# A change to a kernel

A Trainium2 kernel in raw Bass. Each change is traced through the code before it is run; then its result is given, and at the end why.

## The inputs

From the reference program:

~~~python
D_MODEL = 1024
BATCH = 1
SEQ = 2048
DEPTH = 1
DEC_BATCH = 8
DEC_SEQ = 8
PAST_LEN = 4096
PAGE_SIZE = 128
HEAD_DIM = 64
ATTN_WIDTH = D_MODEL // 2
N_HEADS = ATTN_WIDTH // HEAD_DIM
N_KV_HEADS = 2
Q_PER_KV = N_HEADS // N_KV_HEADS
KV_WIDTH = N_KV_HEADS * HEAD_DIM
N_IDX_HEADS = 4
IDX_DIM = 64
TOPK_MAX = 256
Q_BLOCK = 128
ROPE_THETA = 10000.0
SSM_WIDTH = D_MODEL - ATTN_WIDTH
SSM_GROUP = 16
N_SSM_GROUPS = SSM_WIDTH // SSM_GROUP
SSM_STATE = 64
DT_MIN = 1e-3
DT_MAX = 1e-1
D_FF = 4 * D_MODEL
RMS_EPS = 1e-6
NEG = -1e30
OFF_Q = 0
OFF_K = OFF_Q + ATTN_WIDTH
OFF_V = OFF_K + KV_WIDTH
OFF_QI = OFF_V + KV_WIDTH
OFF_KI = OFF_QI + N_IDX_HEADS * IDX_DIM
OFF_WI = OFF_KI + IDX_DIM
OFF_U = OFF_WI + N_IDX_HEADS
IN_WIDTH = OFF_U + SSM_WIDTH
kernel_name = 'hymba_dsa_s5_decoder_step'
~~~

The reference program's inputs, by name, type and shape:

~~~text
x_prompt: float32 [1, 2048, 1024]
x_sample: float32 [8, 8, 1024]
cache_k: float32 [1, 320, 128, 2, 64]
cache_v: float32 [1, 320, 128, 2, 64]
cache_kidx: float32 [1, 320, 128, 64]
state_ssm_re: float32 [1, 8, 32, 64]
state_ssm_im: float32 [1, 8, 32, 64]
page_table: int32 [8, 32]
norm_mix_pre: float32 [1, 1024]
w_in: float32 [1, 1024, 1604]
lambda_re: float32 [1, 32, 64]
lambda_im: float32 [1, 32, 64]
log_dt: float32 [1, 32]
b_re: float32 [1, 32, 64, 16]
b_im: float32 [1, 32, 64, 16]
c_re: float32 [1, 32, 16, 64]
c_im: float32 [1, 32, 16, 64]
d_skip: float32 [1, 512]
w_glu: float32 [1, 512, 512]
b_glu: float32 [1, 512]
w_out: float32 [1, 1024, 1024]
norm_mix_post: float32 [1, 1024]
norm_ffn_pre: float32 [1, 1024]
w_up: float32 [1, 1024, 4096]
w_down: float32 [1, 4096, 1024]
norm_ffn_post: float32 [1, 1024]
~~~

## The kernel

This version passes the check below. Parts that the changes do not touch are left out, as marked.

~~~python
from contextlib import ExitStack
import numpy as np
import concourse.bass as bass
from concourse import mybir
from concourse.alu_op_type import AluOpType as ALU
ACT = mybir.ActivationFunctionType
AX = mybir.AxisListType
F32 = mybir.dt.float32
F32R = mybir.dt.float32r
I32 = mybir.dt.int32
BF16 = mybir.dt.bfloat16
I8 = mybir.dt.int8
P = 128
D = 1024
KD = D // P
SEQ = 2048
NPT = SEQ // P
NT = NPT + 1
NTOK = NT * P
DECB, DECT = 8, 8
NS = DECB * DECT
# ... lines 22 to 24 left out
HD = 64
# ... lines 26 to 37 left out
EPS = 1e-6
NEG = -1e30
def inverse_root(dve, y, mean, root, tmp, step, done):
    dve.reciprocal(y, root).then_inc(step, 1)
    dve.wait_ge(step, done + 1)
    dve.tensor_tensor(tmp, y, y, ALU.mult).then_inc(step, 1)
    dve.wait_ge(step, done + 2)
    dve.tensor_tensor(tmp, tmp, mean, ALU.mult).then_inc(step, 1)
    dve.wait_ge(step, done + 3)
    dve.tensor_scalar(tmp, tmp, -0.5, 1.5, ALU.mult, ALU.add).then_inc(step, 1)
    dve.wait_ge(step, done + 4)
    return dve.tensor_tensor(y, y, tmp, ALU.mult)
def project_inputs(nc, A, ident, out_ok, stored):
    with ExitStack() as ctx:
        sb = lambda n, s, d=F32: ctx.enter_context(nc.sbuf_tensor(n + "_sb1", s, d))
        sem = lambda n: ctx.enter_context(nc.semaphore(n))
        R = {n: sb(n, s) for n, s in (("kiT", [P, NTOK]), ("V", [P, NT, P]), ("wi", [P, NT, NIH]))}
# ... lines 55 to 64 left out
        ssum = sb("ssum", [P, NT])
# ... lines 66 to 69 left out
        newton = newton_s[:]
# ... lines 71 to 87 left out
        sum_ok, rs_mid, rs_ok = sem("sum_ok"), sem("rs_mid"), sem("rs_ok")
        mean_ok, root_ok = sem("mean_ok"), sem("root_ok")
# ... lines 90 to 96 left out
        with nc.Block() as block:
# ... lines 98 to 125 left out
            def _(sp):
# ... lines 127 to 155 left out
            def _(act):
# ... lines 157 to 166 left out
                def evacuate(t):
# ... lines 168 to 174 left out
                    for j, (a, b) in enumerate(BANKS):
                        act.wait_ge(proj_ok, 4 * t + j + 1)
                        act.activation(pr[:, t % 2, a:b], pp[j][:, 0:b - a], ACT.Copy,
                                       scale=rstd[:, t:t + 1]).then_inc(pr_ok, 1)
# ... lines 179 to 203 left out
            def _(dve):
                def low_part(t):
# ... lines 206 to 208 left out
                    mean, root, y = mean_sq[:, t:t + 1], rms[:, t:t + 1], rstd[:, t:t + 1]
# ... lines 210 to 256 left out
            def _(pool):
# ... lines 258 to 275 left out
            def _(pe):
# ... lines 277 to 319 left out
        with nc.Block() as block:
            @block.gpsimd
            def _(pool):
                pool.sem_clear(range(min(s.num for s in spent), max(s.num for s in spent) + 1))
class Count:
# ... lines 325 to 329 left out
    def wait(self):
        self.eng.wait_ge(self.sem, self.n)
# ... lines 332 to 344 left out
def state_space(nc, A, ident, fin_st, keys_pool):
# ... lines 346 to 353 left out
    U8, W, Y, GL = 16, 40, 72, 104
    with ExitStack() as ctx:
        sb = lambda n, s, d=F32: ctx.enter_context(nc.sbuf_tensor(n + "_sb2", s, d))
        sem = lambda n: ctx.enter_context(nc.semaphore(n))
# ... lines 358 to 392 left out
        tab_ok, ur_ok, h_ok, y_st, z_ld = sem("tab_ok"), sem("ur_ok"), sem("h_ok"), sem("y_st"), sem("z_ld")
# ... lines 394 to 402 left out
        with nc.Block() as block:
# ... lines 404 to 411 left out
            def _(sp):
# ... lines 413 to 457 left out
            def _(pool):
# ... lines 459 to 462 left out
            def _(act):
# ... lines 464 to 499 left out
            def _(dve):
# ... lines 501 to 646 left out
            def _(pe):
# ... lines 648 to 676 left out
                pe.wait_ge(bank_free, W)
# ... lines 678 to 702 left out
        with nc.Block() as block:
            @block.gpsimd
            def _(pool):
                pool.sem_clear(range(min(s.num for s in spent), max(s.num for s in spent) + 1))
def blend(nc, A, ident):
    NG, NU, KQ = 4, DFF // P, 2
    ND = NU // KQ
    RING = 3
    nt = lambda g: 4 + (g == NG - 1)
# ... lines 712 to 739 left out
    PPC, NC, NK, NPAIR = KC // PAGE, PAST // KC, PAST + DECT, DECB // 2
# ... lines 741 to 744 left out
        for r in range(NPAIR):
            out += [(("SS", r, c), 1.5) for c in range(NC + 2)] + [(("SE", r), 3.0)]
            out += [(("SV", r, c), 1.5) for c in range(NC + 3)] + [(("SO", r, k), 1.0) for k in range(3)]
        return out
# ... lines 749 to 771 stand in the diff
        for u, c in main:
            out.append(u)
            a += c
            while i < len(side) and b + side[i][1] / 2 <= share * a / whole:
# ... lines 776 to 778 left out
        return out + [u for u, _ in side[i:]]
    samples, first_side = sample_units(), select_units(0) + attend_units(0)
    plan = [u for u, _ in first_side[:2]] + [("SQ",)] + [u for u, _ in first_side[2:14]]
    plan += merge(first_side[14:], samples[1:]) + [("B",)]
    late = [u for s in range(1, 4) for u in select_units(s) + attend_units(s)]
    plan += merge([u for g in range(NG - 1) for u in feed_units(g)], late)
    ended = []
    plan += [u for u, _ in ended + feed_units(NG - 1)] + [("Z",)]
    place = {u: n for n, u in enumerate(plan)}
# ... lines 788 to 794 stand in the diff
    feats_at = {u: [] for u in feed}
    for g in range(NG):
        if g == 0:
            splits_at["B",] += [("wo", 0, 0, k) for k in range(8)]
            feats_at["B",] += [(0, 0), (0, 1)]
        else:
            at = [("D", g - 1, ND - 2, 2), ("D", g - 1, ND - 2, 3), ("D", g - 1, ND - 1, 0), ("D", g - 1, ND - 1, 1)]
            for k in range(8):
                splits_at[at[k // 2]].append(("wo", g, 0, k))
            feats_at["D", g - 1, ND - 1, 2].append((g, 0))
            feats_at["D", g - 1, ND - 1, 3].append((g, 1))
        for i in range(2, nt(g)):
            feats_at["W", g, 0, i - 2].append((g, i))
        splits_at["W", g, 1, 0] += [("wo", g, 1, k) for k in range(8)]
        splits_at["W", g, 1, 1].append(("u", g, 0))
        splits_at["W", g, 1, 2].append(("u", g, 1))
        splits_at["U", g, 1].append(("u", g, 2))
        splits_at["U", g, 2].append(("u", g, 3))
        for m in range(ND - 2):
# ... lines 814 to 818 left out
        splits_at["D", g, ND - 2, 0].append(("d", g, NU - 2))
        splits_at["D", g, ND - 2, 1].append(("d", g, NU - 1))
    splits = [x for u in feed for x in splits_at[u]]
    split_no = {x: n + 1 for n, x in enumerate(splits)}
    feats = [x for u in feed for x in feats_at[u]]
    feat_no = {x: 2 * n for n, x in enumerate(feats)}
    def stream(g):
        out = [("u", g, j) for j in range(4)]
        for m in range(ND - 2):
            out += [("d", g, 2 * m), ("d", g, 2 * m + 1), ("u", g, 2 * m + 4), ("u", g, 2 * m + 5)]
        return out + [("d", g, c) for c in range(NU - 4, NU)]
    slot_of, turn_of, behind_of, loads_at = {}, {}, {}, {u: [] for u in feed}
    at_split = {x: u for u in feed for x in splits_at[u]}
    holder = {}
    for g in range(NG):
        for x in [("wo", g, h, k) for h in range(2) for k in range(8)] + stream(g):
# ... lines 835 to 841 left out
            where = max((feed.index(at_split[o]) for o in old), default=0)
            if x == ("u", g, 3):
                where = feed.index(("N", g, nt(g) - 1))
            loads_at[feed[where]].append(x)
            for s in mine:
                holder[s] = x
    bank_no, freed_by, n_free = {}, [], {"act": 0, "dve": 0}
    def fill(key, engine):
        bank_no[key] = len(freed_by)
# ... lines 851 to 857 stand in the diff
    for u in feed:
        if u[0] == "W":
            fill(u, "act")
        elif u[0] == "N":
# ... lines 862 to 864 left out
            for b in range(1 + (u[1] == NG - 1)):
                fill((*u, b), "act")
                n_hid += 1
                hid_no[*u, b] = n_hid
# ... lines 869 to 875 stand in the diff
                add_no[key] = n_add
            adds_of[u[1]] = n_add
    full_at = lambda key: bank_no[key] + 1
    nb = lambda g: 1 + (g == NG - 1)
    all_up = lambda g, j: full_at(("U", g, j, nb(g) - 1))
    all_down = lambda g, m: full_at(("D", g, m, 1, nt(g) - 1))
# ... lines 882 to 894 stand in the diff
        for t in ts:
            for h, u in pieces(t):
                n += 1
                piece_no[t, h, u] = n
# ... lines 899 to 926 left out
    m_d = nc.dram_tensor("m_d", (NPT, P, SEQ), BF16).ap()
    with ExitStack() as ctx:
# ... lines 929 to 932 left out
        R = {n: ctx.enter_context(nc.sbuf_tensor(n + "_sb", s, F32)) for n, s in (
            ("kT_s", [P, NS]), ("kiT", [P, NTOK]), ("V", [P, NPT, P]), ("wi", [P, NT, NIH]))}
# ... lines 935 to 937 left out
        at = [base]
# ... lines 939 to 943 left out
        X = [place_at(f"x_{n}", [P, KD, 512], F32R) for n in ("hi", "lo")]
        H = place_at("h", [P, 8 * 512], F32R)
        DN = place_at("dn", [P, 8 * 512], F32R)
        UP = place_at("up", [P, 4 * D], F32R)
# ... lines 948 to 951 left out
        gbuf = place_at("gbuf", [P, D])
        xs = place_at("xs", [P, D])
        assert at[0] <= base + MAIN
        ssum, mean, root, rs = (place_at(n, [P, n_stat]) for n in ("ssum", "mean", "root", "rs"))
        newton = place_at("newton", [P, 8])
        side = at[0] + (-at[0] % 64)
        at[0] = side
# ... lines 959 to 966 left out
        at[0] = side
# ... lines 968 to 978 left out
        at[0] = side
        XS = [place_at(f"xs_{n}", [P, KD, NS], F32R) for n in ("hi", "lo")]
# ... lines 981 to 986 left out
        at[0] = base
# ... lines 988 to 990 left out
        at[0] = base
# ... lines 992 to 1009 left out
        acc = lambda i: acc4[:, i, :] if i < 4 else accs[:]
# ... lines 1011 to 1024 left out
        g_pre = raw[:, 3, :]
        x_in = lambda i: (xs[:] if i % 2 else part[:].rearrange("p a n -> p (a n)"))
        f_in = xs[:].rearrange("p (s k q) -> p s k q", s=2, q=P)
        junk = hr[:].rearrange("p a n -> p (a n)")
# ... lines 1029 to 1032 left out
        def split_after(x):
            kind, g = x[0], x[1]
# ... lines 1035 to 1043 left out
        sem = lambda n: ctx.enter_context(nc.semaphore(n + "_b"))
# ... lines 1045 to 1050 left out
        raw_ld, wo_ld = [sem(f"raw_ld{i}_") for i in range(4)], [sem(f"wo_ld{i}_") for i in range(8)]
        hi_ok, lo_ok, ring_full, free_act, free_dve = (sem(x) for x in ("hi_ok", "lo_ok", "ring_full", "free_act", "free_dve"))
# ... lines 1053 to 1055 left out
        ss_ok, mean_ok, root_ok, rs_ok, newt = (sem(x) for x in ("ss_ok", "mean_ok", "root_ok", "rs_ok", "newt"))
        mixn_ok, res_ok, xn_ok, x_hi_ok, yn_ok, y_ok = (sem(x) for x in ("mixn_ok", "res_ok", "xn_ok", "x_hi_ok", "yn_ok", "y_ok"))
        x_ld, gp_ld, gb_ld, x2_ld = [sem("x_ld0_"), sem("x_ld1_")], sem("gp_ld"), sem("gb_ld"), sem("x2_ld")
        x2_st, y_st = [sem(f"x2_st{i}_") for i in range(5)], [sem(f"y_st{i}_") for i in range(5)]
# ... lines 1060 to 1066 left out
        spt_ld, ss_ld, kic_ld, kv_ld = sem("spt_ld"), sem("ss_ld"), [sem(f"kic_ld{i}_") for i in range(3)], [[sem(f"kv_ld{i}_{b}_") for i in range(SLOTS)] for b in range(2)]
# ... lines 1068 to 1073 left out
        wait = lambda eng, s, v: eng.wait_ge(s, v) if v > 0 else None
        def summed(eng, key):
            if sum_by[key] == "dve":
                eng.wait_ge(free_dve, freed_by[bank_no[key]][1])
            elif key[2] == 0:
                eng.wait_ge(free_act, freed_by[bank_no[key]][1])
            else:
                eng.wait_ge(add_pool, add_no[key])
# ... lines 1082 to 1109 left out
        with nc.Block() as block:
            @block.sync
            def _(sp):
                def load(x):
                    wait(sp, lo_ok, behind_of[x])
                    kind, g = x[0], x[1]
                    if kind == "wo":
                        src = A["w_out"][x[3], :, 512 * x[2]:512 * x[2] + 512]
                        sp.dma_start(raw_of(x), src).then_inc(wo_ld[slot_of[x]], 16)
                    else:
                        if x[2] == 3 and kind == "u":
                            sp.wait_ge(xn_ok, last_tile(g))
                        sp.dma_start(raw_of(x), A["w_up" if kind == "u" else "w_down"][x[2]]).then_inc(raw_ld[slot_of[x]], 16)
                def load_features(g, i):
                    t = tile0(g) + i
                    sp.wait_ge(aT_st[t % 2], 16 * (t // 2 + 1)) if t < NPT else sp.wait_ge(aT_st[1], 16 * (NPT // 2))
                    if i == 0:
                        wait(sp, res_ok, tile0(g))
                    for k, name in enumerate(("a_d", "so_d")):
                        wait(sp, f_lo, feat_no[g, i] + k - 1)
                        sp.dma_start(f_in[:, k], A[name][t]).then_inc(f_ld[k], 16)
                def load_x(g, i):
                    t = tile0(g) + i
                    if i == 0:
                        wait(sp, add_pool, adds_of[g - 1] if g else 0)
                    elif i == 1:
                        sp.wait_ge(f_lo, 2 * last_tile(g))
                    else:
                        sp.wait_ge(res_ok, t - 1)
                    sp.dma_start(x_in(i), A["x_all"][t * P:(t + 1) * P, :]).then_inc(x_ld[i % 2], 16)
                def feed_part(u):
                    kind, g = u[0], u[1] if len(u) > 1 else 0
                    if kind == "B":
# ... lines 1143 to 1145 left out
                    if kind == "B":
                        load_features(0, 0)
                    for f, i in feats_at[u]:
                        if i + 1 < nt(f):
                            load_features(f, i + 1)
                    if kind == "D" and (u[2], u[3]) == (ND - 2, 0) and g + 1 < NG:
                        load_features(g + 1, 0)
                    if kind == "W" and u[2:] == (1, 0):
                        wait(sp, yn_ok, tile0(g))
                        sp.dma_start(gbuf[:], A["g_post"]).then_inc(gb_ld, 16)
                        load_x(g, 0)
# ... lines 1157 to 1183 stand in the diff
                        sp.wait_ge(s_full, n_index[t])
                    sp.dma_start(qi[:, n % 2], A["qi_d"][t]).then_inc(qi_ld[n % 2], 16)
                n_index, seen = {}, []
                for ts in SELECT:
# ... lines 1188 to 1190 left out
                def load_query(t, kv):
                    if t:
                        sp.wait_ge(sc_full, score_no[t - 1, QPK * kv + QPK - 1, banks(t - 1) - 1] + 1)
                    rows = slice(HD * kv, HD * kv + HD)
# ... lines 1195 to 1251 left out
                sp.dma_start(R["V"][:], A["V_d"][:, 0:NPT]).then_inc(kv_res, 16)
# ... lines 1253 to 1259 left out
                for u in plan:
                    if u[0] in SAMPLE:
                        sample_loads(sp, 0, u)
                        if u == ("SO", NPAIR - 1, 2):
                            sp.wait_ge(aTs_ok, 4 * NPAIR)
                            sp.dma_start(A["a_d"][NPT], aTs[:]).then_inc(aTs_st, 16)
# ... lines 1266 to 1277 left out
                    elif u[0] == "Z":
                        for i in range(5):
                            sp.wait_ge(y_st[i], 16 * (NG if i < 4 else 1))
# ... lines 1281 to 1283 left out
            def _(pe):
# ... lines 1285 to 1321 left out
                def go_down(g, m, r):
# ... lines 1323 to 1326 left out
                    for h, i in down_banks(g)[2 * r:2 * r + 2]:
                        x = bank(("D", g, m, h, i))
                        tok, col = (slice(i * P, (i + 1) * P) if i < 4 else slice(0, P)), slice(512 * h, 512 * h + 512)
# ... lines 1330 to 1395 left out
                def sample_index(c):
                    rows = slice(HD * (c % 2), HD * (c % 2) + HD)
                    if c <= NC:
# ... lines 1399 to 1403 left out
                        for k in range(2):
                            for b in range(4 * k, 4 * k + 4):
                                src = kic[rows, (c // 2) % 3, b, :] if c < NC else R["kiT"][rows, SEQ + b * DECT:SEQ + (b + 1) * DECT]
# ... lines 1407 to 1409 left out
                    if c:
# ... lines 1411 to 1414 left out
                        wait(pe, wt_ok, w)
# ... lines 1416 to 1418 left out
                def sample_scores(r, c):
# ... lines 1420 to 1431 left out
                    wait(pe, ss_free, n - 1)
# ... lines 1433 to 1466 left out
                def sample_part(u):
                    if u[0] == "SQ":
                        pe.wait_ge(dup_ok, 32)
                        for h in range(NIH):
                            mm = pe.transpose(ring[2][:, h * NS:(h + 1) * NS], qid[:, h].rearrange("p k d -> p (k d)"), ident[0:NS, 0:NS])
# ... lines 1472 to 1482 left out
                for u in plan:
# ... lines 1484 to 1491 left out
                    elif u[0] == "W":
                        project_out(*u[1:])
                    elif u[0] == "N":
# ... lines 1495 to 1500 left out
            def _(act):
                def split(x):
                    s = slot_of[x]
                    act.wait_ge((wo_ld if x[0] == "wo" else raw_ld)[s], 16 * turn_of[x])
                    wait(act, ring_full, split_after(x))
                    if x[0] == "u" and x[2] < 2 and x[1]:
                        act.wait_ge(y_ok, tile0(x[1]))
                    act.activation(split_of(x)[0], raw_of(x), ACT.Copy).then_inc(hi_ok, 1)
                def feature(g, i):
                    wait(act, ring_full, all_down(g - 1, ND - 2 if i < 2 else ND - 1) if g else 0)
                    n = feat_no[g, i]
# ... lines 1512 to 1524 stand in the diff
                    kind = u[0]
                    if kind == "W":
                        g, h, i = u[1:]
                        act.wait_ge(ring_full, full_at(u))
                        wait(act, y_st[i], 16 * g if i < 4 else 0)
                        act.activation(acc(i)[:, 512 * h:512 * h + 512], ring[bank_no[u] % RING][:], ACT.Copy).then_inc(free_act, 1)
                    elif kind == "N":
                        g, i = u[1:]
                        for b in range(2):
                            act.wait_ge(ring_full, full_at((*u, b)))
                            x = ring[bank_no[*u, b] % RING][:].rearrange("p (a q) -> p a q", a=4)
                            dst = X[0][:, 4 * b:4 * b + 4, i * P:(i + 1) * P] if i < 4 else XS[0][:, 4 * b:4 * b + 4, :]
                            act.activation(dst, x[:, :, 0:P if i < 4 else NS], ACT.Copy).then_inc(x_hi_ok, 1)
                    elif kind == "U":
                        g, j = u[1:]
                        for b in range(nb(g)):
                            act.wait_ge(ring_full, full_at((*u, b)))
                            wait(act, h_lo_ok, hid_done(g, j - 2) if j >= 2 else hid_done(g - 1, NU - 1) if g else 0)
                            s, w = (hr, 512) if b == 0 else (hrs, NS)
                            act.activation(s[:, j % 2, :], ring[bank_no[*u, b] % RING][:, 0:w], ACT.Relu).then_inc(free_act, 1)
                    elif kind == "D":
                        g, m, r = u[1:]
                        for h, i in down_banks(g)[2 * r:2 * r + 2]:
                            key = ("D", g, m, h, i)
                            if sum_by[key] != "act":
                                continue
                            act.wait_ge(ring_full, full_at(key))
                            if m == 0:
                                dst = acc(i)[:, 512 * h:512 * h + 512]
                            else:
                                dst = part[:, add_no[key] % 2, :]
                                wait(act, add_pool, add_no[key] - 2)
                            act.activation(dst, ring[bank_no[key] % RING][:], ACT.Copy).then_inc(free_act, 1)
                def behind_late(u):
# ... lines 1559 to 1561 left out
                    for b in range(nb(g)):
                        act.wait_ge(sq_ok, hid_no[*u, b])
                        m = j // 2
                        wait(act, ring_full, all_down(g, m - 2) if m >= 2 else full_at(("W", g, 1, nt(g) - 1)))
                        s, w = (hr, 512) if b == 0 else (hrs, NS)
                        act.activation(hid(j, b)[0][:, 0:w], s[:, j % 2, :], ACT.Copy).then_inc(h_hi_ok, 1)
                def feed_part(u):
                    kind, g = u[0], u[1] if len(u) > 1 else 0
                    behind(before[u])
                    for x in splits_at[u]:
                        split(x)
# ... lines 1573 to 1598 stand in the diff
                        act.wait_ge(causal_ok, n + 1)
                    act.wait_ge(trial_ok, UPPER * n + i + 1)
                    act.activation(junk_a[:, 0:width(t)], score[:, n % 3, 0:width(t)], ACT.Sign, bias=trial[:, 0:1].bitcast(F32),
                                   accum_out=count[:, 0:1]).then_inc(count_ok, 1)
                def select_part(s, p, k):
# ... lines 1604 to 1606 left out
                    if p < len(ts) and k % piece_step(p) == 0 and k // piece_step(p) < len(pieces(ts[p])):
# ... lines 1608 to 1610 left out
                        wait(act, comb_ok, r - 2)
# ... lines 1612 to 1616 left out
                def keep_output(t):
                    n = turn_no["o", t]
                    wait(act, aT_st[t % 2], 16 * (t // 2))
                    act.wait_ge(tr_full, n + 1)
                    act.activation(aT[:, t % 2], tr[n % 2][:].rearrange("p (f q) -> p f q", q=P), ACT.Copy).then_inc(tr_free, 1)
                def keep_prob(t, h, b):
                    i, j = turn_no["p", t, h, b], prob_no[t, h, b]
                    wait(act, pT_used, j - 2)
# ... lines 1625 to 1628 left out
                def raise_scores(t, h):
                    n = head_no[t, h]
                    act.wait_ge(nmx_ok, n + 1)
                    act.activation(prob[:, n % 2, 0:width(t)], prob[:, n % 2, 0:width(t)], ACT.Exp, bias=nmx[:, n % 2:n % 2 + 1],
                                   scale=HD ** -0.5, accum_out=rsum[:, t % 2, h:h + 1]).then_inc(prob_ok, 1)
# ... lines 1634 to 1640 left out
                def sample_part(u):
                    if u[0] == "SQ":
                        act.wait_ge(sc_ready, 1)
                        act.activation(qiS[:].rearrange("p b h t -> p h b t"),
                                       ring[2][:, 0:NIH * NS].rearrange("p (h b t) -> p h b t", h=NIH, t=DECT), ACT.Copy).then_inc(qiS_ok, 1)
                    elif u[0] == "SI" and u[1] <= NC:
# ... lines 1647 to 1649 left out
                        wait(act, wt_full, c - 1)
                        for k in range(2):
                            act.activation(rl[:, (2 * c + k) % 4, 0:m], ring[k][:, 0:m], ACT.Relu).then_inc(rl_ok, 1)
                    elif u[0] == "SF" and u[1] < BITS:
                        act.wait_ge(strial_ok, u[1] + 1)
                        act.activation(sjunk_a[:], smask[:, 0:CUT], ACT.Sign, bias=strial[:].bitcast(F32), scale=-1.0,
                                       accum_out=scount[:, 0:1]).then_inc(scount_ok, 1)
                    elif u[0] == "SE":
                        act.wait_ge(snmx_ok, u[1] + 1)
                        act.activation(sprob[:], sprob[:], ACT.Exp, bias=snmx[:], scale=HD ** -0.5, accum_out=srsum[:]).then_inc(sprob_ok, 1)
                    elif u[0] == "SV" and 0 <= u[2] - 1 <= NC:
# ... lines 1661 to 1663 left out
                        wait(act, sv_ok, n - 2)
# ... lines 1665 to 1668 left out
                    elif u[0] == "SO" and u[2] == 2:
                        r = u[1]
                        act.wait_ge(st_full, (NC + 2) * (r + 1))
                        for par in range(2):
                            for b in range(2):
                                rows, tok = slice(HD * par, HD * par + HD), (2 * r + b) * DECT
                                src = ring[0][rows, b * 64:b * 64 + 64].rearrange("p (f a t) -> p f a t", a=2, t=DECT)[:, :, par, :]
                                act.activation(aTs[rows, :, tok:tok + DECT], src, ACT.Copy).then_inc(aTs_ok, 1)
# ... lines 1677 to 1686 left out
            def _(pool):
                def square(u):
                    g, j = u[1:]
                    for b in range(nb(g)):
                        pool.wait_ge(free_act, freed_by[bank_no[*u, b]][1])
                        s = (hr if b == 0 else hrs)[:, j % 2, :]
                        pool.tensor_tensor(s, s, s, ALU.mult).then_inc(sq_ok, 1)
                def low(u):
                    g, j = u[1:]
                    for b in range(nb(g)):
                        pool.wait_ge(h_hi_ok, hid_no[*u, b])
                        s, w = (hr, 512) if b == 0 else (hrs, NS)
                        a, z = hid(j, b)
                        pool.tensor_tensor(z[:, 0:w], s[:, j % 2, :], a[:, 0:w].bitcast(F32), ALU.subtract).then_inc(h_lo_ok, 1)
                def add(u):
                    g, m, r = u[1:]
                    for h, i in down_banks(g)[2 * r:2 * r + 2]:
                        key = ("D", g, m, h, i)
                        if sum_by[key] != "act" or m == 0:
                            continue
                        pool.wait_ge(free_act, freed_by[bank_no[key]][1])
                        summed(pool, ("D", g, m - 1, h, i))
                        dst = acc(i)[:, 512 * h:512 * h + 512]
                        pool.tensor_tensor(dst, dst, part[:, add_no[key] % 2, :], ALU.add).then_inc(add_pool, 1)
                def feed_part(u):
                    kind, g = u[0], u[1] if len(u) > 1 else 0
                    old = before[u]
                    if old and old[0] == "U":
                        square(old)
# ... lines 1716 to 1722 stand in the diff
                        pool.wait_ge(x_ld[i % 2], 16 * (2 * g + i // 2 + 1))
                        pool.tensor_tensor(acc(i), acc(i), x_in(i), ALU.add).then_inc(res_ok, 1)
                    if kind == "U" and (g, u[2]) == (NG - 1, 0):
# ... lines 1726 to 1738 stand in the diff
                                       channel_multiplier=1).then_inc(ok, 1)
                def select_part(s, p, k):
                    ts = SELECT[s]
                    if p < len(ts) and k == (len(pieces(ts[p])) - 1) * piece_step(p) + 1:
# ... lines 1743 to 1745 left out
                def sample_part(u):
                    sample_loads(pool, 1, u)
                    if u == ("SI", NC):
# ... lines 1749 to 1753 left out
                        for n in range(NKV):
                            rows = slice(HD * n, HD * n + HD)
                            pool.tensor_copy(qz[rows, :, n], q16[rows, :, 0:NS].rearrange("p a (b t) -> p b a t", t=DECT)).then_inc(sprep, 1)
# ... lines 1757 to 1771 left out
            def _(dve):
# ... lines 1773 to 1784 left out
                def behind(u):
                    if u is None:
                        return
                    if u[0] == "N":
                        g, i = u[1:]
                        for b in range(2):
                            dve.wait_ge(x_hi_ok, 2 * (tile0(g) + i) + b + 1)
                            x = ring[bank_no[*u, b] % RING][:].rearrange("p (a q) -> p a q", a=4)
                            at_, w = (slice(i * P, (i + 1) * P), P) if i < 4 else (slice(0, NS), NS)
# ... lines 1794 to 1796 left out
                    elif u[0] == "D":
                        g, m, r = u[1:]
                        for h, i in down_banks(g)[2 * r:2 * r + 2]:
                            key = ("D", g, m, h, i)
                            if sum_by[key] != "dve":
                                continue
                            dve.wait_ge(ring_full, full_at(key))
                            dst, x = acc(i)[:, 512 * h:512 * h + 512], ring[bank_no[key] % RING]
                            if m == 0:
                                dve.tensor_copy(dst, x[:]).then_inc(free_dve, 1)
# ... lines 1807 to 1820 stand in the diff
                    for x in splits_at[u]:
# ... lines 1822 to 1847 stand in the diff
                    s = score[:, turn_s[t] % 3, w0:w0 + w]
                    dve.wait_ge(s_free, index_bank[t, h, min(2 * u + 2, banks(t)) - 1] + 1)
                    x, wi = relu[:, r % 2, 0:w], R["wi"][:, t, h:h + 1]
                    if h == 0:
# ... lines 1852 to 1855 left out
                lower_trial = lambda t: slice(1 + turn_s[t] % 2, 2 + turn_s[t] % 2)
                def settle(k, t, b):
# ... lines 1858 to 1860 left out
                    now = slice(0, 1) if k == 0 else lower_trial(t)
# ... lines 1862 to 1874 left out
                def choose(t, part):
# ... lines 1876 to 1880 left out
                    if part == 0:
                        wait(dve, mask_st[(n + 1) % 2], 16 * ((n + 1) // 2))
# ... lines 1883 to 1885 left out
                        c.step(dve.tensor_scalar(j, s, z(1), 0.0, ALU.is_ge, ALU.add, accum_out=z(2)))
                    elif part == 1:
                        c.up(dve.tensor_scalar(z(2), z(2), float(TOPK), None, ALU.is_ge))
                        c.up(dve.tensor_tensor(z(1), z(1), z(0), ALU.subtract))
                        c.wait()
# ... lines 1891 to 1893 left out
                    elif part == 2:
# ... lines 1895 to 1897 left out
                        c.wait()
# ... lines 1899 to 1931 left out
                def mask_scores(t, h, b):
# ... lines 1933 to 1943 left out
                    dve.tensor_tensor_reduce(out=prob[:, n % 2, 512 * b:512 * b + w], in0=sc[i % 2][:, 0:w],
                                             in1=mk[:, t % 2, 512 * b:512 * b + w], scale=1.0,
                                             scalar=mx[:, n % 2, b - 1:b] if b else -3e38,
                                             op0=ALU.add, op1=ALU.max, accum_out=mx[:, n % 2, b:b + 1]).then_inc(sc_free, 1)
# ... lines 1948 to 1955 left out
                def sample_search(n):
# ... lines 1957 to 1973 left out
                    c.step(dve.tensor_scalar(sjunk[:, CUT:NK], smask[:, CUT:NK], strial[:].bitcast(F32), 0.0, ALU.is_ge, ALU.add,
                                             accum_out=scount[:, 1:2]))
# ... lines 1976 to 2002 left out
                def sample_part(u):
# ... lines 2004 to 2020 left out
                    elif u[0] == "SS" and 0 <= u[2] - 1 <= NC:
# ... lines 2022 to 2026 left out
                        dve.tensor_scalar(sprob[:, k * KC:k * KC + m], ring[n % 2][:, 0:m], 1.0, -3e38, ALU.mult, ALU.max,
                                          accum_out=smx[:, k:k + 1]).then_inc(ss_free, 1)
# ... lines 2029 to 2051 left out
def hybrid_layer(nc, A):
    A = dict(A)
    A["u_d"] = nc.dram_tensor("u_d", (NTOK, G * GC), F32).ap()
    for n in ("qh_d", "ql_d"):
        A[n] = nc.dram_tensor(n, (NT, P, 4, P), F32).ap()
    for n in ("kh_d", "kl_d"):
        A[n] = nc.dram_tensor(n, (P, NTOK), F32).ap()
# ... lines 2059 to 2069 left out
    with ExitStack() as ctx:
        ident = ctx.enter_context(nc.sbuf_tensor("ident_sb", [P, P], F32))
        ident_ld, stored, fin_st, keys_pool, *out_ok = (ctx.enter_context(nc.semaphore(n)) for n in ("ident_ld", "stored", "fin_st", "keys_pool", "out_ok0", "out_ok1"))
        with nc.Block() as block:
            @block.sync
            def _(sp):
# ... lines 2076 to 2141 left out
~~~

## The check

Each version is built for the chip and then run in the instruction-level simulator with its race detector on. The run must end, and the outputs must be finite and agree with the reference within bounds. A version can fail by a data race, a semaphore race, a deadlock, NaN or inf, wrong values, a read of memory that it has not written, or a refusal by the build. The simulator fills memory that was never written with NaN and refuses most reads of bytes that still belong to an earlier tile.

## Change 1, to the kernel above

~~~diff
--- before.py
+++ after.py
@@ -749,23 +749,17 @@
     SAMPLE = ("SQ", "SI", "SF", "SC", "SS", "SE", "SV", "SO")
     def feed_units(g):
         T = nt(g)
-        out = [(("W", g, 0, i), 5.4) for i in range(T)] + [(("W", g, 1, 0), 5.4), (("W", g, 1, 1), 5.4)]
-        for i in range(T):
-            out += [(("M1", g, i), 4.0)]
-            if i + 2 < T and i < 2:
-                out += [(("W", g, 1, i + 2), 5.4)]
-            if i == 1 and T == 5:
-                out += [(("W", g, 1, 4), 5.4)]
-            if i:
-                out += [(("N", g, i - 1), 2.0)]
-            out += [(("M2", g, i), 4.0)]
-        out += [(("N", g, T - 1), 2.0)]
+        out = [(("W", g, 0, i), 5.4) for i in range(T)]
+        at = [(2 * i, ("W", g, 1, i), 5.4) for i in range(T)] + [(2 * i + 12, ("N", g, i), 2.0) for i in range(T)]
+        at += [(2 * i + 3 + k, ("M", g, i, k), 0.8) for i in range(T) for k in range(9)]
+        out += [(u, c) for _, u, c in sorted(at, key=lambda x: (x[0], x[1][0] != "W", x[1][2]))]
         for j in range(NU):
             out += [(("U", g, j), 5.4)]
             if j % 2 and j >= 3:
                 out += [(("D", g, j // 2 - 1, q), 2.7) for q in range(T)]
-        out += [(("D", g, ND - 1, q), 2.7) for q in range(T)]
-        return out + [(("E", g), 4.0)]
+        at = [(2 * q, ("D", g, ND - 1, q), 2.7) for q in range(T)]
+        at += [(min(2 * i + 3, 2 * T - 1) + k if k < 4 else max(2 * i + 7, 2 * T + i), ("E", g, i, k), 0.8) for i in range(T) for k in range(5)]
+        return out + [(u, c) for _, u, c in sorted(at, key=lambda x: (x[0], x[1][0] != "D", x[1][2]))]
     def merge(main, side):
         whole, share = sum(c for _, c in main), sum(c for _, c in side) * 1.04
         out, a, b, i = [], 0.0, 0.0, 0
@@ -788,7 +782,8 @@
     for g in range(1, NG):
         assert place["A", g, n_bank(g) + 5] < place["D", g - 1, ND - 2, 0]
     feed = [u for u in plan if u[0] not in ("S", "A", "AB", *SAMPLE)]
-    queued = [u for u in feed if u[0] not in ("M1", "M2")]
+    is_last = lambda u: u[2] == nt(u[1]) - 1 and u[3] == 0
+    queued = [u for u in feed if u[0] not in "ME" or is_last(u)]
     before = {u: None for u in feed}
     before.update(zip(queued[1:], queued))
     splits_at = {u: [] for u in feed}
@@ -851,7 +846,7 @@
         n_free[engine] += 1
         freed_by.append((engine, n_free[engine]))
     tiles_of = lambda g: range(nt(g))
-    down_banks = lambda g: [(h, i) for h in range(2) for i in tiles_of(g)]
+    down_banks = lambda g: [(h, i) for i in tiles_of(g) for h in range(2)]
     beside_search = lambda u: any(v[0] == "S" for v in plan[max(place[u] - 4, 0):place[u] + 5])
     sum_by, add_no, n_add, adds_of = {}, {}, 0, {}
     hid_no, n_hid = {}, 0
@@ -869,7 +864,7 @@
         elif u[0] == "D":
             for h, i in down_banks(u[1])[2 * u[3]:2 * u[3] + 2]:
                 key = ("D", u[1], u[2], h, i)
-                sum_by[key] = "act" if i % 2 or beside_search(u) else "dve"
+                sum_by[key] = "act" if h or beside_search(u) else "dve"
                 fill(key, sum_by[key])
                 if u[2] and sum_by[key] == "act":
                     n_add += 1
@@ -882,13 +877,16 @@
     hid_done = lambda g, j: hid_no["U", g, j, nb(g) - 1]
     tile0 = lambda g: 4 * g
     last_tile = lambda g: tile0(g) + nt(g)
-    stat_no, chain_no, n = {}, {}, 0
+    sq_no, mean_no, root_no, rs_no, col_of = {}, {}, {}, {}, {}
+    steps = {"M": {0: sq_no, 5: sq_no, 1: mean_no, 6: mean_no, 2: root_no, 7: root_no, 3: rs_no, 8: rs_no},
+             "E": {0: sq_no, 1: mean_no, 2: root_no, 3: rs_no}}
+    norm_of = lambda u: (*u[:3], u[3] // 5)
     for u in feed:
-        if u[0] in ("M1", "M2", "E"):
-            chain_no[u] = len(chain_no)
-            stat_no[u] = n
-            n += nt(u[1]) if u[0] == "E" else 1
-    n_stat = n
+        if u[0] in steps and u[3] in steps[u[0]]:
+            no = steps[u[0]][u[3]]
+            no[norm_of(u)] = len(no) + 1
+            col_of.setdefault(norm_of(u), len(col_of))
+    n_stat = len(col_of)
     turn_s = {t: n for n, t in enumerate(t for ts in SELECT for t in ts)}
     piece_no, index_bank, n, m = {}, {}, 0, 0
     for ts in SELECT:
@@ -1157,27 +1155,28 @@
                         load_x(g, 1)
                         sp.wait_ge(lo_ok, split_no["wo", g, 1, 7])
                         sp.dma_start(g_pre, A["g_ffn_pre"]).then_inc(gp_ld, 16)
-                    if kind == "M1":
+                    if kind == "M" and u[3] == 5:
                         t = tile0(g) + u[2]
                         sp.wait_ge(res_ok, t + 1)
                         sp.dma_start(x2_d[t], acc(u[2])).then_inc(x2_st[u[2]], 16)
-                    if kind == "M2" and u[2] + 2 < nt(g):
-                        load_x(g, u[2] + 2)
+                        if u[2] + 2 < nt(g):
+                            load_x(g, u[2] + 2)
                     if kind == "U" and u[2] == 0:
                         sp.wait_ge(mixn_ok, last_tile(g))
                         sp.dma_start(gbuf[:], A["g_ffn"]).then_inc(gb_ld, 16)
-                    if kind == "E":
+                    if kind == "E" and is_last(u):
                         sp.wait_ge(ring_full, all_down(g, ND - 1))
                         for i in tiles_of(g):
                             dst = UP[:, i * D:(i + 1) * D].bitcast(F32) if i < 4 else xs[:]
                             if i == 4:
                                 sp.wait_ge(res_ok, last_tile(g))
                             sp.dma_start(dst, x2_d[tile0(g) + i]).then_inc(x2_ld, 16)
-                        for i in tiles_of(g):
-                            t = tile0(g) + i
-                            sp.wait_ge(y_ok, t + 1)
-                            dst, src = (A["y_p"][t * P:(t + 1) * P, :], acc(i)) if t < NPT else (A["y_s"], acc(i)[0:NS, :])
-                            sp.dma_start(dst, src).then_inc(y_st[i], 16)
+                    if kind == "E" and u[3] == 4:
+                        i = u[2]
+                        t = tile0(g) + i
+                        sp.wait_ge(y_ok, t + 1)
+                        dst, src = (A["y_p"][t * P:(t + 1) * P, :], acc(i)) if t < NPT else (A["y_s"], acc(i)[0:NS, :])
+                        sp.dma_start(dst, src).then_inc(y_st[i], 16)
                 def load_index(t):
                     n = turn_s[t]
                     if n >= 2:
@@ -1512,13 +1511,15 @@
                     for k in range(2):
                         act.wait_ge(f_ld[k], 16 * (n // 2 + 1))
                         act.activation(feat(i)[0][:, 4 * k:4 * k + 4], f_in[:, k], ACT.Copy).then_inc(f_hi, 1)
-                def square_sum(u, i):
-                    col = stat_no[u] + (i if u[0] == "E" else 0)
-                    act.activation(junk, acc(i), ACT.Square, accum_out=ssum[:, col:col + 1]).then_inc(ss_ok, 1)
-                def square_root(u, m):
-                    n = stat_no[u]
-                    act.wait_ge(mean_ok, chain_no[u] + 1)
-                    act.activation(root[:, n:n + m], mean[:, n:n + m], ACT.Sqrt).then_inc(root_ok, 1)
+                def square_sum(u):
+                    x = norm_of(u)
+                    wait(act, ss_ok, sq_no[x] - 1)
+                    act.activation(junk, acc(u[2]), ACT.Square, accum_out=ssum[:, col_of[x]:col_of[x] + 1]).then_inc(ss_ok, 1)
+                def square_root(u):
+                    x = norm_of(u)
+                    z = slice(col_of[x], col_of[x] + 1)
+                    act.wait_ge(mean_ok, mean_no[x])
+                    act.activation(root[:, z], mean[:, z], ACT.Sqrt).then_inc(root_ok, 1)
                 def behind(u):
                     if u is None:
                         return
@@ -1573,26 +1574,21 @@
                     behind_late(before[u])
                     for f in feats_at[u]:
                         feature(*f)
-                    if kind == "M1":
-                        i = u[2]
-                        act.wait_ge(free_act, freed_by[bank_no["W", g, 1, i]][1])
+                    if kind == "M" and u[3] == 0:
+                        act.wait_ge(free_act, freed_by[bank_no["W", g, 1, u[2]]][1])
                         wait(act, h_lo_ok, hid_done(g - 1, NU - 1) if g else 0)
-                        wait(act, ss_ok, stat_no[u])
-                        square_sum(u, i)
-                        square_root(u, 1)
-                    elif kind == "M2":
+                        square_sum(u)
+                    elif kind == "M" and u[3] == 5:
                         act.wait_ge(res_ok, tile0(g) + u[2] + 1)
-                        square_sum(u, u[2])
-                        square_root(u, 1)
-                    elif kind == "E":
+                        square_sum(u)
+                    elif kind == "E" and u[3] == 0:
                         act.wait_ge(h_lo_ok, hid_done(g, NU - 1))
-                        for i in tiles_of(g):
-                            for h in range(2):
-                                key = ("D", g, ND - 1, h, i)
-                                summed(act, key)
-                            act.wait_ge(ss_ok, stat_no[u] + i)
-                            square_sum(u, i)
-                        square_root(u, nt(g))
+                        for h in range(2):
+                            key = ("D", g, ND - 1, h, u[2])
+                            summed(act, key)
+                        square_sum(u)
+                    elif kind in "ME" and u[3] in (2, 7):
+                        square_root(u)
                 def count_upper(t, i):
                     n = turn_s[t]
                     if i == 0:
@@ -1716,7 +1712,7 @@
                         low(old)
                     elif old and old[0] == "D":
                         add(old)
-                    if kind == "M1":
+                    if kind == "M" and u[3] == 4:
                         i = u[2]
                         t = tile0(g) + i
                         pool.wait_ge(mixn_ok, t + 1)
@@ -1726,13 +1722,13 @@
                         pool.wait_ge(xn_ok, last_tile(g))
                         pool.memset(HS[:].bitcast(F32), 0.0).then_inc(pad_ok, 1)
                         pool.wait_ge(pad_ok, 1)
-                    if kind == "E":
-                        for i in tiles_of(g):
-                            t = tile0(g) + i
-                            pool.wait_ge(x2_ld, 16 * last_tile(g))
-                            pool.wait_ge(yn_ok, t + 1)
-                            z = UP[:, i * D:(i + 1) * D].bitcast(F32) if i < 4 else xs[:]
-                            pool.tensor_tensor(acc(i), acc(i), z, ALU.add).then_inc(y_ok, 1)
+                    if kind == "E" and u[3] == 4:
+                        i = u[2]
+                        t = tile0(g) + i
+                        pool.wait_ge(x2_ld, 16 * last_tile(g))
+                        pool.wait_ge(yn_ok, t + 1)
+                        z = UP[:, i * D:(i + 1) * D].bitcast(F32) if i < 4 else xs[:]
+                        pool.tensor_tensor(acc(i), acc(i), z, ALU.add).then_inc(y_ok, 1)
                 def causal(z, t, ok):
                     d = z[:, t * P:(t + 1) * P]
                     pool.affine_select(out=d, in_=d, compare_op=ALU.is_ge, fill=NEG, base=0, pattern=[[-1, P]],
@@ -1807,14 +1803,18 @@
                             else:
                                 summed(dve, ("D", g, m - 1, h, i))
                                 dve.tensor_tensor(dst, x[:], dst, ALU.add).then_inc(free_dve, 1)
-                def inverse(u, m):
-                    n = stat_no[u]
-                    s = slice(n, n + m)
-                    dve.wait_ge(ss_ok, n + m)
-                    dve.tensor_scalar(mean[:, s], ssum[:, s], 1.0 / D, EPS, ALU.mult, ALU.add).then_inc(mean_ok, 1)
-                    dve.wait_ge(root_ok, chain_no[u] + 1)
-                    inverse_root(dve, rs[:, s], mean[:, s], root[:, s], newton[:, 0:m], newt, 4 * chain_no[u]).then_inc(rs_ok, 1)
-                    dve.wait_ge(rs_ok, chain_no[u] + 1)
+                def mean_square(u):
+                    x = norm_of(u)
+                    z = slice(col_of[x], col_of[x] + 1)
+                    dve.wait_ge(ss_ok, sq_no[x])
+                    dve.tensor_scalar(mean[:, z], ssum[:, z], 1.0 / D, EPS, ALU.mult, ALU.add).then_inc(mean_ok, 1)
+                def scale(u, weight, done):
+                    x, i = norm_of(u), u[2]
+                    z = slice(col_of[x], col_of[x] + 1)
+                    dve.wait_ge(root_ok, root_no[x])
+                    inverse_root(dve, rs[:, z], mean[:, z], root[:, z], newton[:, 0:1], newt, 4 * (rs_no[x] - 1)).then_inc(rs_ok, 1)
+                    dve.wait_ge(rs_ok, rs_no[x])
+                    dve.scalar_tensor_tensor(out=acc(i), in0=acc(i), scalar=rs[:, z], in1=weight, op0=ALU.mult, op1=ALU.mult).then_inc(done, 1)
                 def feed_part(u):
                     kind, g = u[0], u[1] if len(u) > 1 else 0
                     behind(before[u])
@@ -1822,26 +1822,18 @@
                         split(x)
                     for f in feats_at[u]:
                         feature(*f)
-                    n = stat_no.get(u, 0)
-                    if kind == "M1":
-                        inverse(u, 1)
+                    if kind in "ME" and u[3] in (1, 6):
+                        mean_square(u)
+                    elif kind == "M" and u[3] == 3:
                         dve.wait_ge(gb_ld, 16 * (2 * g + 1))
-                        i = u[2]
-                        dve.scalar_tensor_tensor(out=acc(i), in0=acc(i), scalar=rs[:, n:n + 1], in1=gbuf[:],
-                                                 op0=ALU.mult, op1=ALU.mult).then_inc(mixn_ok, 1)
-                    elif kind == "M2":
-                        inverse(u, 1)
-                        i = u[2]
+                        scale(u, gbuf[:], mixn_ok)
+                    elif kind == "M" and u[3] == 8:
                         dve.wait_ge(gp_ld, 16 * (g + 1))
-                        dve.wait_ge(x2_st[i], 16 * (g + 1) if i < 4 else 16)
-                        dve.scalar_tensor_tensor(out=acc(i), in0=acc(i), scalar=rs[:, n:n + 1], in1=g_pre,
-                                                 op0=ALU.mult, op1=ALU.mult).then_inc(xn_ok, 1)
-                    elif kind == "E":
-                        inverse(u, nt(g))
+                        dve.wait_ge(x2_st[u[2]], 16 * (g + 1) if u[2] < 4 else 16)
+                        scale(u, g_pre, xn_ok)
+                    elif kind == "E" and u[3] == 3:
                         dve.wait_ge(gb_ld, 16 * (2 * g + 2))
-                        for i in tiles_of(g):
-                            dve.scalar_tensor_tensor(out=acc(i), in0=acc(i), scalar=rs[:, n + i:n + i + 1], in1=gbuf[:],
-                                                     op0=ALU.mult, op1=ALU.mult).then_inc(yn_ok, 1)
+                        scale(u, gbuf[:], yn_ok)
                 def combine(t, h, u):
                     r = piece_no[t, h, u]
                     w0, w = 1024 * u, part_w(width(t), 1024, u)
~~~

### Trace

1. Hunks in order.
 - `feed_units`: M1/M2/E become `("M",g,i,k)` with k 0–8 and `("E",g,i,k)` with k 0–4, placed by sorted positions.
 - `queued`: also holds `M` and `E` units where `is_last` is true.
 - `down_banks`: tile-major, so unit r holds both halves of tile r.
 - `sum_by`: act for h=1 or beside a search.
 - Statistics: `sq_no`, `mean_no`, `root_no`, `rs_no`, `col_of` replace `stat_no` and `chain_no`.
 - SP: x2 store and `load_x` at M5, x2 loads at the last E0, y store at E4.
 - ACT: squares at M0, M5, E0; roots at k 2 and 7.
 - Pool: residual at M4, y sum at E4.
 - DVE: means at k 1 and 6, scalings at M3, M8, E3.

2. Order for T=4. W half 1 sits at 0,2,4,6; M(i,k) at 2i+3+k; N(i) at 2i+12. M(0) spans 3–11 and N(0) is at 12; M(3) spans 9–17 and N(3) is at 18. For T=5, W(1,4) is at 8, still before N(0) at 12. A tie at 12 between N(0) and M(1,7) harms nothing. Every W precedes every N, so X is not overwritten under a later projection.

3. Is each projection evacuated before its square? W(1,0) is handled by `behind` at W(1,1), position 2; M(0,0) is at 3. W(1,2) is handled at 6 and M(2,0) is at 7. W(1,3) has no later W, but M(3,0) is queued, and `behind(before[u])` runs before `square_sum`. T=5: W(1,3) at 8 before M(3,0) at 9, and W(1,4) at M(4,0), position 11. Closed by `is_last`.

4. Tail for T=4: D(q) at 0,2,4,6; E(0) at 3–6 and 8; E(1) at 5–8 and 9; E(2) at 7–10 and 11; E(3) at 7–10 and 13. D(0) is drained at 2 before E(0,0) at 3; D(2) at 6 before E(2,0) at 7; D(3) is drained in E(3,0), which sorts after E(2,0). DVE, ACT and Pool all handle it in that unit, so ACT's `summed` can be met. T=5: D(4) at 8, E(3,0) and E(4,0) at 9 in that order, D(3) drained at 8.

5. Down banks. T=4 gives 8 pairs in 4 units, T=5 gives 10 in 5. The final key is still `(1, nt-1)`, so `all_down` names the last bank. With three ring banks, the second bank of D(r+1) reuses the first bank of D(r), freed on entering unit r+1, where `behind` comes first. No cycle there.

6. Could changing the summing engine race on `acc`? At m=0 ACT or DVE writes after `ring_full`; the next m calls `summed` on the previous key, covering `free_dve`, `free_act` and `add_pool`. `part` reuse waits `add_pool` at `add_no[key] - 2`, and Pool adds in the same feed order.

7. Counts. In group 0 the squares at equal positions are sorted by tile, and ACT runs the same feed, so `ss_ok` reaches `sq_no[x]` with square x. M0 and M5 share one counter in that order. Means, roots and scalings each have their own counter in feed order. First Newton base is 0, second 4; each `inverse_root` adds four to `newt` and its last write adds to `rs_ok`, waited before `rs` is read and before newton is reused. DVE reading a fresh `mean` is covered by `root_ok`, which follows `mean_ok`. Columns: 8+4 per group for three groups, 10+5 for the last, 51 in all, as before.

8. `junk` is `hr`. M0 keeps `wait(act, h_lo_ok, ...)`; each square waits for the previous one. At M5 the old code had no such wait because the root blocked; `wait(act, ss_ok, sq_no[x] - 1)` now covers it. The next Relu into `hr` follows M(T-1,7), whose root waits for a mean computed after the last square.

9. Residual inputs. `x_in` is `part` for even i, `xs` for odd. M(0,5) at 8 loads tile 2 after `res_ok` 1; Pool needs it at M(2,4), position 11. M(1,5) loads tile 3 after `res_ok` 2; M(2,5) of the last group loads tile 4 after 3. The `x_ld` counts cannot mix: the second load of each parity follows the first one's consumer. In group 3 the i=4 x2 load enters `xs` after `res_ok` 17.

10. In-place scaling M8 must not overrun the x2 store. `dve.wait_ge(x2_st[u[2]], ...)` stands, and the store is issued at M5, three positions earlier. The Trainium skill's DMA page says the full semaphore increment means the data has landed; the wait uses 16·(g+1) on a per-tile semaphore. ACT's concurrent read is finished through `ss_ok`.

11. y sum. x2 loads go into UP at E(T-1,0), position 7 (T=5: 9), behind `all_down`. The first E4 is at 8 (T=5: 10), so SP does not block on `y_ok` before issuing them. Pool waits the total 16·`last_tile(g)`: 64 for group 0, 272 for group 3, exactly the loads issued. The `yn_ok` order is tiles 0,1,2,3 at 6,8,10,10; `y_ok` at 8,9,11,13; T=5 gives 10–13 and 15. The next group's u splits wait `y_ok` at `tile0`; its W evacuations wait `y_st`; gbuf reload waits `yn_ok`.

12. Wait cycles: root waits a mean one unit earlier, scaling waits a root one earlier, Pool waits scaling one earlier, SP and ACT at M5 wait M4. All engines walk the same plan, and at the positions traced above each of these waits looks back or inside its unit.

13. Merge weights change: M+E per group goes from 36 to 44.8, a group from 432.8 to 441.6 (taking NU=32). At D(2,14,0) the main part is 1287.2/1324.8 = 0.9716; times 1.04 this is 1.010, above 1, so late work is out before it and the g=3 assertion holds. The late groups grow with s, so g=1 and g=2 look easier; their exact costs are in lines left out. Margin is thin but positive.

14. Names: `is_last` is evaluated only for M and E tuples, and `kind in "ME"` is false for W, N, U, D, B, Z. The head of `behind_late` and PE's dispatch are left out; nothing printed there needs the old names. Operands keep their engines and memories; one-column slices are legal.

15. Weighing: no fault found. The riskiest access is the last tile's E0 square of an accumulator still being drained; the queued last E plus `summed(act, key)` closes it. Next is the x2 load into UP, closed by `all_down` and the late E4. Residual risk is an unseen plan assertion or left-out line. The forecast is a pass.

Verdict before the run: it passes the check (chance of passing: 85 in 100).

### Result

The version passed the check. It also gave the right result on a Trainium2 chip.

## Why change 1 passed

A near version deadlocked:

~~~text
DeadlockException: Deadlock detected!
simulate(): machine quiescent with 64 timeline(s) still parked — deadlock:
  core 0 I-10986: parked on SemWait { wait: SyncWait { sync_type: semaphore, id: 170, ant_name: Some("lo_ok_b"), wait_mode: sem_ge_imm, wait_value: Some(17), wait_reg: None }, receive_overhead_ns: 0 }
  core 0 I-13523: parked on SemWait { wait: SyncWait { sync_type: semaphore, id: 172, ant_name: Some("free_act_b"), wait_mode: sem_ge_imm, wait_value: Some(5), wait_reg: None }, receive_overhead_ns: 29 }
~~~

From that version to this one:

~~~diff
--- before.py
+++ after.py
@@ -751,6 +751,6 @@
         T = nt(g)
         out = [(("W", g, 0, i), 5.4) for i in range(T)]
-        at = [(2 * i, ("W", g, 1, i), 5.4) for i in range(T)] + [(2 * i + 10, ("N", g, i), 2.0) for i in range(T)]
-        at += [(2 * i + 1 + k, ("M", g, i, k), 0.8) for i in range(T) for k in range(9)]
+        at = [(2 * i, ("W", g, 1, i), 5.4) for i in range(T)] + [(2 * i + 12, ("N", g, i), 2.0) for i in range(T)]
+        at += [(2 * i + 3 + k, ("M", g, i, k), 0.8) for i in range(T) for k in range(9)]
         out += [(u, c) for _, u, c in sorted(at, key=lambda x: (x[0], x[1][0] != "W", x[1][2]))]
         for j in range(NU):
~~~

The weakest place is the first norm step. `("M", g, i, 0)` on ACT waits `freed_by[bank_no["W", g, 1, u[2]]][1]` on `free_act`. ACT itself makes that increment, but only in `behind(before[...])` of the next queued unit.

Here `2 * i + 3 + k` puts M(i,0) one position after W(1,i+1) at 2i+2, so the bank is already drained. The last tile has no later W. `is_last` puts its M(T-1,0) in `queued`, so `behind` drains W(1,T-1) before the wait.

The near version used `2 * i + 1 + k`. M(0,0) stood at position 1, before W(1,1) at 2, and was not queued. In group 0 the four half-0 copies give `free_act` 1 to 4, and W(0,1,0) would give 5. ACT therefore waited for its own later instruction, at the same count, 5, as the parked `free_act_b` wait.

The `lo_ok_b` wait for 17 follows. Sixteen `wo` splits come first, and the 17th is `("u", 0, 0)`, placed at W(0,1,1), which ACT never reached. The message names no engines, so assigning I-13523 to PE, whose bank for W(0,1,3) also waits `free_act` 5, and I-10986 to SP, whose load of `("d", 0, 0)` waits for that split, is likely.

The rule comes from the code: an engine must issue a deferred drain before its own wait for it. The move of N from +10 to +12 keeps its distance from M; that move alone was not run.

The trace in hindsight. The forecast was right. Step 3 decided it: it placed W(1,2)'s drain at 6 against M(2,0) at 7, and closed the last tile with `is_last`. The near version fails in exactly that relation.

Step 9 is false in one number: "M(2,5) of the last group loads tile 4 after 3". There t is 16, and the line waits `res_ok` for t - 1 = 15.

The other positions, the 51 columns, 64 and 272, and 1287.2/1324.8 recount correctly. Step 13 rested on left-out lines for groups 1 and 2, and step 14 for PE's dispatch and the head of `behind_late`. The build and both runs settle these doubts for this plan.

To carry over. When a static plan is split into finer units and an engine drains a unit only on entering the next queued one, check for each wait on that drain that the draining unit comes earlier in the same engine's order, for the first tile and for the last tile, which has no successor.
